# Layer-0 meta-token attention scores: PSUM bank assignment, mask matmul and the gather into SBUF

A Trainium2 kernel in Tile, reviewed for correctness before it was run.

## The reference

~~~python
import jax
import jax.numpy as jnp
from jax import lax
import numpy as np
D_MODEL = 1024
BATCH = 1
SEQ = 256
DEPTH = 2
N_META = 16
LRU_WIDTH = 512
LRU_HEADS = 8
LRU_HEAD_DIM = LRU_WIDTH // LRU_HEADS
CONV_WIDTH = 4
LRU_C = 8.0
MLA_HEADS = 8
Q_LORA = 384
KV_LORA = 256
QK_NOPE = 64
QK_ROPE = 32
QK_DIM = QK_NOPE + QK_ROPE
V_DIM = 64
MLA_WIDTH = MLA_HEADS * V_DIM
ROPE_THETA = 10000.0
ATTN_BLOCK = 128
D_MIX = LRU_WIDTH + MLA_WIDTH
SPLIT_1 = LRU_WIDTH
SPLIT_2 = 2 * LRU_WIDTH
SPLIT_3 = 2 * LRU_WIDTH + Q_LORA
SPLIT_4 = 2 * LRU_WIDTH + Q_LORA + KV_LORA
D_IN = 2 * LRU_WIDTH + Q_LORA + KV_LORA + QK_ROPE
PEER_HEADS = 8
N_KEYS = 128
N_EXPERTS = N_KEYS * N_KEYS
PEER_TOPK = 16
D_QUERY = 256
D_SUBKEY = D_QUERY // 2
PEER_CHUNK = 128
EPS = 1e-6
NEG_INF = -1e30
kernel_name = "hymba_rglru_mla_peer_trunk"
def rms_norm(x, g):
    xf = x.astype(jnp.float32)
    y = xf * lax.rsqrt(jnp.mean(xf * xf, axis=-1, keepdims=True) + EPS)
    return (y * g.astype(jnp.float32)).astype(x.dtype)
def rope(x, pos):
    half = x.shape[-1] // 2
    freq = ROPE_THETA ** (-jnp.arange(half, dtype=jnp.float32) / half)
    ang = pos[:, None] * freq[None, :]
    cos = jnp.cos(ang)[:, None, :]
    sin = jnp.sin(ang)[:, None, :]
    xf = x.astype(jnp.float32)
    x1, x2 = xf[..., :half], xf[..., half:]
    return jnp.concatenate([x1 * cos - x2 * sin, x2 * cos + x1 * sin], axis=-1).astype(x.dtype)
def causal_conv(x, w, b):
    T = x.shape[1]
    xp = jnp.pad(x, ((0, 0), (CONV_WIDTH - 1, 0), (0, 0)))
    out = xp[:, 0:T] * w[0]
    for k in range(1, CONV_WIDTH):
        out = out + xp[:, k:k + T] * w[k]
    return out + b
def rg_lru(xc, wa, ba, wx, bx, lam):
    B, T, W = xc.shape
    xb = xc.reshape(B, T, LRU_HEADS, LRU_HEAD_DIM)
    r = jax.nn.sigmoid(jnp.einsum('bthi,hij->bthj', xb, wa) + ba).reshape(B, T, W)
    i = jax.nn.sigmoid(jnp.einsum('bthi,hij->bthj', xb, wx) + bx).reshape(B, T, W)
    log_a = -LRU_C * r.astype(jnp.float32) * jax.nn.softplus(-lam.astype(jnp.float32))
    a = jnp.exp(log_a)
    mult = jnp.sqrt(-jnp.expm1(2.0 * log_a))
    bterm = mult * (i * xc).astype(jnp.float32)
    def combine(left, right):
        a1, b1 = left
        a2, b2 = right
        return a1 * a2, a2 * b1 + b2
    _, h = lax.associative_scan(combine, (a, bterm), axis=1)
    return h.astype(xc.dtype)
def causal_block_attention(q, k, v):
    B, T, H, _ = q.shape
    n_pad = (-T) % ATTN_BLOCK
    padw = ((0, 0), (n_pad, 0), (0, 0), (0, 0))
    q, k, v = jnp.pad(q, padw), jnp.pad(k, padw), jnp.pad(v, padw)
    Tp = T + n_pad
    nb = Tp // ATTN_BLOCK
    qb = jnp.moveaxis(q.reshape(B, nb, ATTN_BLOCK, H, QK_DIM), 1, 0)
    kpos = jnp.arange(Tp)
    scale = 1.0 / np.sqrt(QK_DIM).astype(np.float32)
    def one_block(args):
        q_blk, b_idx = args
        qpos = b_idx * ATTN_BLOCK + jnp.arange(ATTN_BLOCK)
        s = jnp.einsum('bqhd,bkhd->bhqk', q_blk, k).astype(jnp.float32) * scale
        mask = (kpos[None, :] <= qpos[:, None]) & (kpos[None, :] >= n_pad)
        s = jnp.where(mask[None, None], s, NEG_INF)
        p = jax.nn.softmax(s, axis=-1).astype(v.dtype)
        return jnp.einsum('bhqk,bkhd->bqhd', p, v)
    o = lax.map(one_block, (qb, jnp.arange(nb)))
    o = jnp.moveaxis(o, 0, 1).reshape(B, Tp, H, V_DIM)
    return o[:, n_pad:]
def mla_group(c_q, c_kv, k_r, q_ln_g, w_uq, kv_ln_g, w_ukv, q_hn_g, k_hn_g):
    B, T, _ = c_q.shape
    pos = jnp.arange(T, dtype=jnp.float32)
    q = (rms_norm(c_q, q_ln_g) @ w_uq).reshape(B, T, MLA_HEADS, QK_DIM)
    kv = (rms_norm(c_kv, kv_ln_g) @ w_ukv).reshape(B, T, MLA_HEADS, QK_NOPE + V_DIM)
    k_nope, v = kv[..., :QK_NOPE], kv[..., QK_NOPE:]
    k_rope = jnp.broadcast_to(k_r[:, :, None, :], (B, T, MLA_HEADS, QK_ROPE))
    k = jnp.concatenate([k_nope, k_rope], axis=-1)
    q = rms_norm(q, q_hn_g)
    k = rms_norm(k, k_hn_g)
    q = jnp.concatenate([q[..., :QK_NOPE], rope(q[..., QK_NOPE:], pos)], axis=-1)
    k = jnp.concatenate([k[..., :QK_NOPE], rope(k[..., QK_NOPE:], pos)], axis=-1)
    o = causal_block_attention(q, k, v)
    return o.reshape(B, T, MLA_WIDTH)
def peer(h, wq, subkeys, u, v):
    B, T, D = h.shape
    q = (h @ wq).reshape(B, T, PEER_HEADS, 2, D_SUBKEY)
    s = jnp.einsum('bthpd,pkd->bthpk', q, subkeys).astype(jnp.float32)
    top_s, top_i = lax.top_k(s, PEER_TOPK)
    cand_s = (top_s[..., 0, :, None] + top_s[..., 1, None, :]).reshape(B, T, PEER_HEADS, PEER_TOPK * PEER_TOPK)
    cand_i = (top_i[..., 0, :, None] * N_KEYS + top_i[..., 1, None, :]).reshape(B, T, PEER_HEADS, PEER_TOPK * PEER_TOPK)
    best_s, best_pos = lax.top_k(cand_s, PEER_TOPK)
    experts = jnp.take_along_axis(cand_i, best_pos, axis=-1)
    gates = jax.nn.softmax(best_s, axis=-1).astype(h.dtype)
    n_tok = B * T
    n_chunks = -(-n_tok // PEER_CHUNK)
    pad = n_chunks * PEER_CHUNK - n_tok
    hk = PEER_HEADS * PEER_TOPK
    hf = jnp.pad(h.reshape(n_tok, D), ((0, pad), (0, 0))).reshape(n_chunks, PEER_CHUNK, D)
    ef = jnp.pad(experts.reshape(n_tok, hk), ((0, pad), (0, 0))).reshape(n_chunks, PEER_CHUNK, hk)
    gf = jnp.pad(gates.reshape(n_tok, hk), ((0, pad), (0, 0))).reshape(n_chunks, PEER_CHUNK, hk)
    def one_chunk(args):
        hc, ec, gc = args
        uc = jnp.take(u, ec, axis=0)
        act = jax.nn.gelu(jnp.einsum('cd,ckd->ck', hc, uc), approximate=False)
        vc = jnp.take(v, ec, axis=0)
        return jnp.einsum('ck,ckd->cd', gc * act, vc)
    out = lax.map(one_chunk, (hf, ef, gf)).reshape(n_chunks * PEER_CHUNK, D)
    return out[:n_tok].reshape(B, T, D)
def setup_inputs(seed: int = 0) -> dict:
    key = jax.random.key(seed)
    ks = jax.random.split(key, 32)
    f32 = jnp.float32
    def nrm(k, shape, scale):
        return jax.random.normal(k, shape, f32) * scale
    def gain(k, n):
        return 1.0 + 0.01 * jax.random.normal(k, (DEPTH, n), f32)
    u0 = jax.random.uniform(ks[9], (DEPTH, LRU_WIDTH), f32, 0.9, 0.999)
    a0 = u0 ** (1.0 / LRU_C)
    lru_lambda = jnp.log(a0) - jnp.log1p(-a0)
    return {
        "x": nrm(ks[0], (BATCH, SEQ, D_MODEL), 1.0),
        "meta_tokens": nrm(ks[1], (N_META, D_MODEL), 1.0),
        "mix_norm_g": gain(ks[2], D_MODEL),
        "w_in": nrm(ks[3], (DEPTH, D_MODEL, D_IN), D_MODEL ** -0.5),
        "conv_w": nrm(ks[4], (DEPTH, CONV_WIDTH, LRU_WIDTH), CONV_WIDTH ** -0.5),
        "conv_b": nrm(ks[5], (DEPTH, LRU_WIDTH), 0.01),
        "lru_wa": nrm(ks[6], (DEPTH, LRU_HEADS, LRU_HEAD_DIM, LRU_HEAD_DIM), LRU_HEAD_DIM ** -0.5),
        "lru_ba": nrm(ks[7], (DEPTH, LRU_HEADS, LRU_HEAD_DIM), 0.01),
        "lru_wx": nrm(ks[8], (DEPTH, LRU_HEADS, LRU_HEAD_DIM, LRU_HEAD_DIM), LRU_HEAD_DIM ** -0.5),
        "lru_bx": nrm(ks[10], (DEPTH, LRU_HEADS, LRU_HEAD_DIM), 0.01),
        "lru_lambda": lru_lambda,
        "q_lora_norm_g": gain(ks[11], Q_LORA),
        "w_uq": nrm(ks[12], (DEPTH, Q_LORA, MLA_HEADS * QK_DIM), Q_LORA ** -0.5),
        "kv_lora_norm_g": gain(ks[13], KV_LORA),
        "w_ukv": nrm(ks[14], (DEPTH, KV_LORA, MLA_HEADS * (QK_NOPE + V_DIM)), KV_LORA ** -0.5),
        "q_head_norm_g": gain(ks[15], QK_DIM),
        "k_head_norm_g": gain(ks[16], QK_DIM),
        "lru_out_norm_g": gain(ks[17], LRU_WIDTH),
        "attn_out_norm_g": gain(ks[18], MLA_WIDTH),
        "w_out": nrm(ks[19], (DEPTH, D_MIX, D_MODEL), D_MIX ** -0.5),
        "ffn_norm_g": gain(ks[20], D_MODEL),
        "peer_wq": nrm(ks[21], (DEPTH, D_MODEL, PEER_HEADS * D_QUERY), D_MODEL ** -0.5),
        "peer_subkeys": nrm(ks[22], (DEPTH, 2, N_KEYS, D_SUBKEY), D_SUBKEY ** -0.5),
        "peer_u": nrm(ks[23], (DEPTH, N_EXPERTS, D_MODEL), D_MODEL ** -0.5),
        "peer_v": nrm(ks[24], (DEPTH, N_EXPERTS, D_MODEL), D_MODEL ** -0.5),
    }
def reference(x, meta_tokens, mix_norm_g, w_in, conv_w, conv_b, lru_wa, lru_ba, lru_wx, lru_bx,
              lru_lambda, q_lora_norm_g, w_uq, kv_lora_norm_g, w_ukv, q_head_norm_g, k_head_norm_g,
              lru_out_norm_g, attn_out_norm_g, w_out, ffn_norm_g, peer_wq, peer_subkeys, peer_u, peer_v):
    B = x.shape[0]
    meta = jnp.broadcast_to(meta_tokens.astype(x.dtype)[None], (B, N_META, D_MODEL))
    h = jnp.concatenate([meta, x], axis=1)
    for l in range(DEPTH):
        z = rms_norm(h, mix_norm_g[l]) @ w_in[l]
        x_lru = z[..., :SPLIT_1]
        gate = z[..., SPLIT_1:SPLIT_2]
        c_q = z[..., SPLIT_2:SPLIT_3]
        c_kv = z[..., SPLIT_3:SPLIT_4]
        k_r = z[..., SPLIT_4:]
        xc = causal_conv(x_lru, conv_w[l], conv_b[l])
        y_lru = rg_lru(xc, lru_wa[l], lru_ba[l], lru_wx[l], lru_bx[l], lru_lambda[l]) * jax.nn.gelu(gate, approximate=False)
        y_att = mla_group(c_q, c_kv, k_r, q_lora_norm_g[l], w_uq[l], kv_lora_norm_g[l], w_ukv[l],
                          q_head_norm_g[l], k_head_norm_g[l])
        mixed = jnp.concatenate([rms_norm(y_lru, lru_out_norm_g[l]), rms_norm(y_att, attn_out_norm_g[l])], axis=-1)
        h = h + mixed @ w_out[l]
        h = h + peer(rms_norm(h, ffn_norm_g[l]), peer_wq[l], peer_subkeys[l], peer_u[l], peer_v[l])
    return h[:, N_META:]
_drawn_inputs = setup_inputs
def setup_inputs(seed=0):
    import zlib
    import numpy as np
    out = dict(_drawn_inputs(seed))
    spreads = {}
    factors = {'mix_norm_g': 3.805,
     'lru_ba': 8.0,
     'lru_bx': 8.0,
     'q_lora_norm_g': 8.0,
     'kv_lora_norm_g': 6.183,
     'q_head_norm_g': 8.0,
     'k_head_norm_g': 8.0,
     'lru_out_norm_g': 8.0,
     'attn_out_norm_g': 6.972,
     'ffn_norm_g': 8.0,
     'peer_wq': 4.132,
     'peer_subkeys': 4.116,
     'peer_u': 4.571,
     'peer_v': 4.087}
    for name, (base, spread) in spreads.items():
        noise = np.random.default_rng([zlib.crc32(name.encode()), seed]).standard_normal(out[name].shape)
        drawn = base * np.exp(spread * noise) if base else spread * noise
        out[name] = jnp.asarray(drawn.astype(out[name].dtype))
    for name, factor in factors.items():
        out[name] = (out[name] * factor).astype(out[name].dtype)
    return out
~~~

## The kernel before

This version failed with a data race:

~~~text
PsumBankConflict: PSUM bank conflict (core 0): PE WRITE(ps_u_1261) and the earlier PE WRITE(ps_u_1261) both use PSUM bank 2, partitions 0-31, and nothing orders them: the earlier instruction is PE instruction #591 and engine PE is only synchronized with PE instructions through #586. PSUM collision: two Tensor Engine matmuls from different row tiles (stationary operands at SBUF partitions 0 and 64, tiling mode 64x32) write the same PSUM bank quadrant (partitions 0-15 and 0-15) without ordering. The PE array runs different row tiles of one tiling mode concurrently; on trn2 this is NRT error 1004 (PSUM_COLLISION) at 4 or more fp32 columns per matmul and silently wrong sums at 1-2 columns. Order the two with a semaphore wait, or put them on different banks. (neuron-cc's scheduler fences such pairs, in a pass concourse does not run; Tile serializes the accesses to each PSUM bank.)
Prior Instruction I-1262 :  PE Matmult out=[dt.float32@ps_u_1261_set:[[512, 16], [1, 16]]] in=[dt.float32@kg_746_set:[[1088, 64], [1, 16]], dt.float32@qg_768_set:[[1632, 64], [1, 16]]] start_tensor_calc=True stop_tensor_calc=False tile_size=(64, 32) tile_position=(0, 0) 
Current Instruction I-1265 :  PE Matmult out=[dt.float32@ps_u_1261_set+16:[[512, 16], [1, 16]]] in=[dt.float32@kg_746_set+69632:[[1088, 64], [1, 16]], dt.float32@qg_768_set+104448:[[1632, 64], [1, 16]]] start_tensor_calc=True stop_tensor_calc=False tile_size=(64, 32) tile_position=(64, 0) 
~~~

Parts that the change does not touch are left out, as marked.

~~~python
import numpy as np
import concourse.bass as bass
import concourse.tile as tile
from concourse import mybir
F32 = mybir.dt.float32
F32R = mybir.dt.float32r
F16 = mybir.dt.float16
BF16 = mybir.dt.bfloat16
I32 = mybir.dt.int32
U32 = mybir.dt.uint32
AF = mybir.ActivationFunctionType
ALU = mybir.AluOpType
AX = mybir.AxisListType
PSUM = bass.MemoryType.PSUM
L = 2
D = 1024
S = 256
NM = 16
T = NM + S
TN = 128
H = 8
NK = 128
EPS = 1e-6
NEG = -1e30
TT3 = ((0, 128), (128, 128), (144, 128))
QT = ((16, 144), (144, 272))
C_MIX, C_FFN, C_CW, C_CB, C_BA, C_BX, C_LAM = 0, 8, 16, 32, 36, 40, 44
C_QL, C_KVL, C_LO, C_AO, C_QN, C_QR, C_KN, C_KR = 48, 51, 53, 57, 61, 62, 63, 64
NCOL = 65
K_ID, K_COS, K_SIN, K_TRI = 0, 128, 400, 672
K_SQN, K_SQR, K_SKR, K_HS, K_ONE, K_I16, K_VM = 800, 832, 848, 856, 872, 873, 889
NCST = K_VM + 512
N_IN, N_OUT, N_WQ = 14, 8, 16
RING = 96
GSCALE = 1024.0
# ... lines 36 to 101 left out
def trunk(tc, a, out, dbg=None):
    nc = tc.nc
    V, A, P, G = nc.vector, nc.scalar, nc.tensor, nc.gpsimd
# ... lines 105 to 113 left out
    with ctx:
        per = ctx.enter_context(tc.tile_pool(name="per", bufs=1))
        raw_p = ctx.enter_context(tc.tile_pool(name="raw", bufs=3))
        hl_p = ctx.enter_context(tc.tile_pool(name="hl", bufs=2))
        par = ctx.enter_context(tc.tile_pool(name="par", bufs=1))
        psp = ctx.enter_context(tc.tile_pool(name="psp", bufs=2, space=PSUM))
        PB = {"u": 2, "g": 2, "v": 4}
        def ps(tag):
            return psp.tile([128, 512], F32, name="ps_" + tag, tag=tag, bufs=PB[tag])
# ... lines 123 to 136 left out
        PF = 3
        def issue(n):
            while st["dma"] < min(n, len(order)):
                w, l, b = order[st["dma"]]
                t = raw_p.tile([128, D], F32, name="raw", tag="raw")
# ... lines 142 to 144 left out
        def conv(n):
            while st["conv"] < min(n, len(order)):
# ... lines 147 to 149 left out
                hi = hl_p.tile([128, D], F32R, name="hi", tag="hi")
                lo = hl_p.tile([128, D], F32R, name="lo", tag="lo")
# ... lines 152 to 155 left out
        def block(kind, l, b):
# ... lines 157 to 160 left out
            return hls.pop(k)
        def mm3(o, w, xhi, xlo, first=True):
            hi, lo = w
            for c in range(8):
                s = slice(c * 128, c * 128 + 128)
                P.matmul(o, hi[:, s], xhi[:, c], start=first and c == 0, stop=False, skip_group_check=True)
                P.matmul(o, hi[:, s], xlo[:, c], start=False, stop=False, skip_group_check=True)
            for c in range(8):
                s = slice(c * 128, c * 128 + 128)
                P.matmul(o, lo[:, s], xhi[:, c], start=False, stop=c == 7, skip_group_check=True)
        cst = per.tile([128, NCST], F32, name="cst")
        hT = per.tile([128, 8, T], F32, name="hT")
        def split_tiles():
            return per.tile([128, 8, T], F32R, name="hnh", tag="hnh"), per.tile([128, 8, T], F32R, name="hnl", tag="hnl")
        idb = per.tile([128, 128], BF16, name="idb")
        trib = per.tile([128, 128], BF16, name="trib")
        nhalf = per.tile([128, 24], F32, name="nhalf")
# ... lines 178 to 184 left out
        def chan_norm(pool, sq, nch, width, bank="g"):
            sp = ps(bank)
            for k, (t0, w) in enumerate(TT3):
                for c in range(nch):
                    P.matmul(sp[:, k:k + 1], sq[:, c, t0:t0 + w], one, start=c == 0, stop=c == nch - 1, skip_group_check=True)
            ms = pool.tile([128, 3], F32, name="ms", tag="ms")
            rs = pool.tile([128, 3], F32, name="rs", tag="rs")
# ... lines 192 to 206 left out
        def mixing(l, col):
            with tc.tile_pool(name="mix", bufs=1) as mp:
                def mt(shape, dt, name, bufs=1):
                    return mp.tile(shape, dt, name=name, tag=name, bufs=bufs)
# ... lines 211 to 290 left out
                    V.tensor_tensor(out=s, in0=s, in1=sinb, op=ALU.mult)
                    V.tensor_tensor(out=x, in0=x, in1=cosb, op=ALU.mult)
                    V.tensor_tensor(out=x, in0=x, in1=s, op=ALU.add)
                rope(kr)
                kg = mt([128, 4, T], F32, "kg")
                ksq = mt([128, 4, T], F32, "ksq")
                for b in range(4):
                    o = ps("v")[:, :T]
                    for k in range(2):
                        P.matmul(o, ukv[:, k, b * 128:b * 128 + 128], ckn[:, k], start=k == 0, stop=k == 1)
                    A.activation(kg[:, b], o, AF.Copy, scale=col[:, C_KN:C_KN + 1])
                    A.activation(ksq[:, b], o, AF.Square)
                qg = mt([128, 6, T], F32, "qg")
                qsq = mt([128, 6, T], F32, "qsq")
                for b in range(6):
                    o = ps("v")[:, :T]
                    for k in range(3):
                        P.matmul(o, uq[:, k, b * 128:b * 128 + 128], cqn[:, k], start=k == 0, stop=k == 2)
                    cc = C_QN if b < 4 else C_QR
                    A.activation(qg[:, b], o, AF.Copy, scale=col[:, cc:cc + 1])
                    A.activation(qsq[:, b], o, AF.Square)
                    if b == 0:
                        skp = ps("g")
                        for k, (t0, w) in enumerate(TT3):
                            for j in range(5):
                                lt = ksq[:, j, t0:t0 + w] if j < 4 else zs[:, 5, t0:t0 + w]
                                rh = cst[:, K_SQN + 8 * j:K_SQN + 8 * j + 8] if j < 4 else cst[:, K_SKR:K_SKR + 8]
                                P.matmul(skp[:, 8 * k:8 * k + 8], lt, rh, start=j == 0, stop=j == 4, skip_group_check=True)
                        mk = mt([128, 3, 8], F32, "mk")
                        rk = mt([128, 3, 8], F32, "rk")
                        V.tensor_scalar(out=mk.rearrange("p a b -> p (a b)"), in0=skp[:, 0:24], scalar1=1.0 / 96, scalar2=EPS, op0=ALU.mult, op1=ALU.add)
                        pow_rstd(rk.rearrange("p a b -> p (a b)"), mk.rearrange("p a b -> p (a b)"), 24)
                v = mt([128, 3, 512], F32, "v")
                ckm = mt([128, 2, 128], F32, "ckm")
                for c in range(2):
                    V.tensor_copy(ckm[:, c].rearrange("p (h t) -> p h t", h=8), bc(ckn[:, c, 0:16], 1, 8))
                for k, (t0, w) in enumerate(((0, 16), (16, 128), (144, 128))):
                    o = ps("v")
                    for c in range(2):
                        lt = ckm[:, c] if k == 0 else ckn[:, c, t0:t0 + w]
                        P.matmul(o, lt, ukv[:, c, 512:1024], start=c == 0, stop=c == 1)
                    if k == 0:
                        V.tensor_tensor(out=v[:, 0], in0=o, in1=cst[:, K_VM:K_VM + 512], op=ALU.mult)
                    else:
                        A.activation(v[:, k], o, AF.Copy)
                krh = mt([128, 2, T], F32, "krh")
                o = ps("g")
                for k, (t0, w) in enumerate(TT3):
                    P.transpose(o[:8, t0:t0 + w], rk[:, k], ident)
                rkT = mt([8, T], F32, "rkT")
                V.tensor_copy(rkT, o[:8, :T])
                for b in range(6):
                    o = ps("g")
                    P.matmul(o[:, :T], sel[:, b], rkT)
                    if b < 4:
                        V.tensor_tensor(out=kg[:, b], in0=kg[:, b], in1=o[:, :T], op=ALU.mult)
                    else:
                        V.tensor_tensor(out=krh[:, b - 4], in0=kr, in1=o[:, :T], op=ALU.mult)
                for b in range(2):
                    rope(qg[:, 4 + b])
                ri = mt([128, 2, 4, T], F32, "ri")
                for c in range(4):
                    for k, wg in enumerate((wa, wx)):
                        o = ps("v")[:, :T]
                        P.matmul(o, wg[:, c], xc[:, c])
                        A.activation(ri[:, k, c], o, AF.Tanh, scale=0.5, bias=hb[:, 4 * k + c:4 * k + c + 1])
                sqp = ps("g")
                qtl = ((16, 128), (144, 128)) + (((0, 16),) if l == 0 else ())
                for k, (t0, w) in enumerate(qtl):
                    for j in range(6):
                        rh = cst[:, K_SQN + 8 * j:K_SQN + 8 * j + 8] if j < 4 else cst[:, K_SQR + 8 * (j - 4):K_SQR + 8 * (j - 4) + 8]
                        P.matmul(sqp[:w, 8 * k:8 * k + 8], qsq[:, j, t0:t0 + w], rh, start=j == 0, stop=j == 5, skip_group_check=True)
                mq = mt([128, 3, 8], F32, "mq")
                rq = mt([128, 2, 3, 8], F32, "rq")
                mqf = mq.rearrange("p a b -> p (a b)")
                sets = [(128, 0, 16)] + ([(16, 16, 24)] if l == 0 else [])
                for n, c0, c1 in sets:
                    V.tensor_scalar(out=mqf[:n, c0:c1], in0=sqp[:n, c0:c1], scalar1=1.0 / 96, scalar2=EPS, op0=ALU.mult, op1=ALU.add)
                    pow_rstd(mqf[:n, c0:c1], mqf[:n, c0:c1], c1 - c0)
                    for k, f in enumerate((1.0, -1.0)):
                        V.tensor_scalar(out=rq[:, k].rearrange("p a b -> p (a b)")[:n, c0:c1], in0=mqf[:n, c0:c1], scalar1=f / float(np.sqrt(np.float32(96.0))), scalar2=None, op0=ALU.mult)
                at = mt([128, 4, T], F32, "at")
                tn = mt([128, 4, T], F32, "tn")
                bt = mt([128, 4, T], F32, "bt")
                for c in range(4):
                    th = ri[:, 0, c]
                    A.activation(at[:, c], th, AF.Tanh, scale=c4[:, 2, c:c + 1], bias=c4[:, 2, c:c + 1])
                    A.activation(tn[:, c], th, AF.Tanh, scale=c4[:, 1, c:c + 1], bias=c4[:, 1, c:c + 1])
                    A.activation(th, th, AF.Exp, scale=c4[:, 1, c:c + 1], bias=c4[:, 1, c:c + 1])
                def lru():
                    for c in range(4):
                        V.scalar_tensor_tensor(out=at[:, c], in0=ri[:, 0, c], scalar=1.0, in1=at[:, c], op0=ALU.add, op1=ALU.mult)
                        V.tensor_scalar(out=at[:, c], in0=at[:, c], scalar1=1.0, scalar2=None, op0=ALU.add)
                        V.tensor_tensor(out=bt[:, c], in0=at[:, c], in1=at[:, c], op=ALU.mult)
                        V.scalar_tensor_tensor(out=bt[:, c], in0=bt[:, c], scalar=1.0, in1=tn[:, c], op0=ALU.add, op1=ALU.mult)
                        V.scalar_tensor_tensor(out=ri[:, 1, c], in0=ri[:, 1, c], scalar=1.0, in1=xc[:, c], op0=ALU.add, op1=ALU.mult)
                        yield
                    for c in range(4):
                        A.activation(bt[:, c], bt[:, c], AF.Sqrt, scale=-0.25)
                        V.tensor_tensor(out=bt[:, c], in0=bt[:, c], in1=ri[:, 1, c], op=ALU.mult)
                        V.tensor_tensor_scan(out=tn[:, c], data0=at[:, c], data1=bt[:, c], initial=0.0, op0=ALU.mult, op1=ALU.add)
                        V.tensor_tensor(out=tn[:, c], in0=tn[:, c], in1=gg[:, c], op=ALU.mult)
                        A.activation(bt[:, c], tn[:, c], AF.Square)
                        yield
                lg = lru()
                mh, ml = split_tiles()
                if l:
                    V.memset(ksq[:, :, 0:16], 0.0)
                    V.tensor_copy(mh[:, 4:8, 0:16], ksq[:, :, 0:16])
                    V.tensor_copy(ml[:, 4:8, 0:16], ksq[:, :, 0:16])
                ob = mt([128, 2, 512], F32, "ob")
                oss = mt([128, 4], F32, "oss")
                V.memset(oss, 1.0)
                def att_out(n, O, rsum, k, t0):
                    on = ob[:n, k % 2]
                    V.tensor_tensor(out=on.rearrange("p (h d) -> p h d", h=8), in0=O[:n].rearrange("p (h d) -> p h d", h=8), in1=bc(rsum, 2, 64), op=ALU.mult)
                    o2 = mt([128, 512], F32, "o2", 2)[:n]
                    A.activation(o2, on, AF.Square, accum_out=oss[:n, k:k + 1])
                    V.tensor_scalar(out=oss[:n, k:k + 1], in0=oss[:n, k:k + 1], scalar1=1.0 / 512, scalar2=EPS, op0=ALU.mult, op1=ALU.add)
                    pow_rstd(oss[:n, k:k + 1], oss[:n, k:k + 1], 1)
                    A.activation(o2, on, AF.Copy, scale=oss[:n, k:k + 1])
                    tp = ps("g")
                    for c in range(4):
                        P.transpose(tp[:, c * n:c * n + n], o2[:, c * 128:c * 128 + 128], ident[:n, :n])
                    for c in range(4):
                        g = col[:, C_AO + c:C_AO + c + 1]
                        A.activation(mh[:, 4 + c, t0:t0 + n], tp[:, c * n:c * n + n], AF.Copy, scale=g)
                        V.scalar_tensor_tensor(out=ml[:, 4 + c, t0:t0 + n], in0=tp[:, c * n:c * n + n], scalar=g, in1=mh[:, 4 + c, t0:t0 + n].bitcast(F32), op0=ALU.mult, op1=ALU.subtract)
                for k, (q0, q1) in enumerate(QT):
                    Pm = mt([128, 8, T], F32, "sq")
                    mx = mt([128, 8], F32, "mx", 2)
                    sm = mt([128, 8], F32, "sm", 2)
                    O = ps("v")
                    Ss = {}
                    def score(h):
                        s_ = ps("u")
                        Ss[h] = s_
                        r, rr = 64 * (h % 2), 32 * (h % 4)
                        P.matmul(s_[:, :q1], qg[r:r + 64, h // 2, q0:q1], kg[r:r + 64, h // 2, 0:q1], start=True, stop=False, skip_group_check=True)
                        P.matmul(s_[:, :q1], qg[rr:rr + 32, 4 + h // 4, q0:q1], krh[rr:rr + 32, h // 4, 0:q1], start=False, stop=False, skip_group_check=True, tile_position=(rr, 0))
                        P.matmul(s_[:, q0:q1], idb, trib, start=False, stop=True, skip_group_check=True)
                    def soft(h):
                        s_ = Ss[h]
                        V.reduce_max(out=mx[:, h:h + 1], in_=s_[:, :q1], axis=AX.X)
                        V.tensor_tensor(out=mx[:, h:h + 1], in0=mx[:, h:h + 1], in1=rq[:, 1, k, h:h + 1], op=ALU.mult)
                        A.activation(Pm[:, h, :q1], s_[:, :q1], AF.Exp, scale=rq[:, 0, k, h:h + 1], bias=mx[:, h:h + 1], accum_out=sm[:, h:h + 1])
                    def pv(h):
                        nt = k + 1
                        tp = ps("g")
                        for i in range(nt):
                            P.transpose(tp[:, i * 128:i * 128 + 128], Pm[:, h, 16 + i * 128:144 + i * 128], ident)
                        pt = mt([128, 256], F32, "pt", 2)
                        V.tensor_copy(pt[:, :nt * 128], tp[:, :nt * 128])
                        for i in range(nt):
                            P.matmul(O[:, h * 64:h * 64 + 64], pt[:, i * 128:i * 128 + 128], v[:, 1 + i, h * 64:h * 64 + 64], start=h == 0 and i == 0, stop=False, skip_group_check=True)
                    score(0)
                    score(1)
                    for h in range(8):
                        soft(h)
                        if h + 2 < 8:
                            score(h + 2)
                        if h:
                            pv(h - 1)
                        next(lg, None)
                    pv(7)
                    pmc = mt([128, 8, 16], F32, "pmc", 2)
                    V.tensor_copy(pmc, Pm[:, :, 0:16])
                    tp = ps("g")
                    P.transpose(tp[:, 0:128], pmc.rearrange("p a b -> p (a b)"), ident)
                    pt = mt([128, 256], F32, "pt", 2)
                    V.tensor_copy(pt[:, :128], tp[:, :128])
                    P.matmul(O, pt[:, :128], v[:, 0], start=False, stop=True, skip_group_check=True)
                    V.reciprocal(sm, sm)
                    att_out(128, O, sm, k, q0)
                if l == 0:
                    s_ = ps("u")
                    for h in range(8):
                        r, rr = 64 * (h % 2), 32 * (h % 4)
                        w = s_[:16, h * 16:h * 16 + 16]
                        P.matmul(w, qg[r:r + 64, h // 2, 0:16], kg[r:r + 64, h // 2, 0:16], start=True, stop=False, skip_group_check=True)
                        P.matmul(w, qg[rr:rr + 32, 4 + h // 4, 0:16], krh[rr:rr + 32, h // 4, 0:16], start=False, stop=False, skip_group_check=True, tile_position=(rr, 0))
                        P.matmul(w, idb[0:16, 0:16], trib[0:16, 0:16], start=False, stop=True, skip_group_check=True)
                    mx = mt([16, 8], F32, "mx0")
                    sm = mt([16, 8], F32, "sm0")
                    p0 = mt([16, 8, 16], F32, "p0")
                    sv = s_[:16, :128].rearrange("p (h k) -> p h k", h=8)
                    V.tensor_reduce(out=mx, in_=sv, axis=AX.X, op=ALU.max)
                    V.tensor_tensor(out=p0, in0=sv, in1=bc(mx, 2, 16), op=ALU.subtract)
                    V.tensor_tensor(out=p0, in0=p0, in1=bc(rq[:16, 0, 2], 2, 16), op=ALU.mult)
                    A.activation(p0, p0, AF.Exp)
                    V.tensor_reduce(out=sm, in_=p0, axis=AX.X, op=ALU.add)
                    V.reciprocal(sm, sm)
                    tp = ps("g")
                    P.transpose(tp[:, 0:16], p0.rearrange("p a b -> p (a b)"), ident[:16, :16])
                    pt = mt([128, 256], F32, "pt", 2)
                    V.tensor_copy(pt[:, :16], tp[:, :16])
                    O = ps("v")
                    P.matmul(O[:16], pt[:, :16], v[:, 0], start=True, stop=True)
                    att_out(16, O, sm, 2, 0)
                for _ in lg:
                    pass
                rb = chan_norm(mp, bt, 4, 512)
                for c in range(4):
                    t = mt([128, T], F32, "nt", 2)
                    V.scalar_tensor_tensor(out=t, in0=tn[:, c], scalar=col[:, C_LO + c:C_LO + c + 1], in1=rb, op0=ALU.mult, op1=ALU.mult)
                    A.activation(mh[:, c], t, AF.Copy)
                    V.tensor_tensor(out=ml[:, c], in0=t, in1=mh[:, c], op=ALU.subtract)
                for b in range(N_OUT):
                    w = block("w_out", l, b)
                    o = ps("u")[:, :T]
                    mm3(o, w, mh, ml)
                    V.tensor_tensor(out=hT[:, b], in0=hT[:, b], in1=o, op=ALU.add)
        def topk16(pool, src, nh, n, tv, ti):
            w = pool.tile([128, n], F32, name="tkw", tag="tkw%d" % n, bufs=2)
            V.max(out=tv[:, 0:8], in_=src)
            V.max_index(out=ti[:, 0:8], in_max=tv[:, 0:8], in_values=src)
            V.match_replace(out=w, in_to_replace=tv[:, 0:8], in_values=src, imm_value=-3.0e38)
            V.max(out=tv[:, 8:16], in_=w)
            V.max_index(out=ti[:, 8:16], in_max=tv[:, 8:16], in_values=w)
        def select_idx(pool, tv, ti, nh, scale, names):
            bv = pool.tile([128, nh, 16], F32, name="bv", tag="bv%d" % nh)
            bp = pool.tile([128, nh, 16], U32, name="bp", tag="bp%d" % nh)
            for h in range(nh):
                cd = pool.tile([128, 256], F32, name="cd", tag="cd", bufs=2)
                V.tensor_tensor(out=cd.rearrange("p (a b) -> p a b", a=16), in0=bc(tv[:, h, 0], 2, 16), in1=bc(tv[:, h, 1], 1, 16), op=ALU.add)
                topk16(pool, cd, 1, 256, bv[:, h], bp[:, h])
                yield 2.2
            tf = pool.tile([128, nh, 2, 16], F32, name="tf", tag="tf%d" % nh)
            V.tensor_copy(tf, ti)
            ab = pool.tile([128, 2, nh, 16], I32, name="ab", tag="ab%d" % nh)
            V.tensor_single_scalar(out=ab[:, 0], in_=bp.bitcast(I32), scalar=4, op=ALU.logical_shift_right)
            V.tensor_single_scalar(out=ab[:, 1], in_=bp.bitcast(I32), scalar=15, op=ALU.bitwise_and)
            af = pool.tile([128, 2, nh, 16], F32, name="af", tag="af%d" % nh)
            V.tensor_copy(af, ab)
            yield 0.8
            ix = pool.tile([128, 2, nh, 16], F32, name="ix", tag="ix%d" % nh)
            i16 = cst[:, K_I16:K_I16 + 16]
            for k in range(2):
                for h in range(nh):
                    eq = pool.tile([128, 16, 16], F32, name="eq", tag="eq", bufs=2)
                    V.tensor_tensor(out=eq, in0=bc(af[:, k, h], 2, 16), in1=bc(i16, 1, 16), op=ALU.is_equal)
                    V.tensor_tensor(out=eq, in0=eq, in1=bc(tf[:, h, k], 1, 16), op=ALU.mult)
                    V.tensor_reduce(out=ix[:, k, h], in_=eq, axis=AX.X, op=ALU.add)
                    yield 1.0
            sm = pool.tile([128, nh], F32, name="gsm", tag="gsm%d" % nh)
            ga = pool.tile([128, nh, 16], F32, name="ga", tag="ga%d" % nh)
            V.tensor_tensor(out=ga, in0=bv, in1=bc(bv[:, :, 0], 2, 16), op=ALU.subtract)
            A.activation(ga, ga, AF.Exp)
            V.tensor_reduce(out=sm, in_=ga, axis=AX.X, op=ALU.add)
            V.reciprocal(sm, sm)
            if scale != 1.0:
                V.tensor_scalar(out=sm, in0=sm, scalar1=scale, scalar2=None, op0=ALU.mult)
            V.tensor_tensor(out=ga, in0=ga, in1=bc(sm, 2, 16), op=ALU.mult)
            names["ga"], names["ix"] = ga, ix
            yield 1.0
        def peer(l, col, sk):
            with tc.tile_pool(name="peer", bufs=1) as pp:
                hnh, hnl = split_tiles()
                act = pp.tile([128, RING, S], F32, name="act")
                iota = pp.tile([128, 128, 16], F16, name="iota")
                G.iota(iota, pattern=[[1, 128], [0, 16]], base=0, channel_multiplier=0, allow_small_or_imprecise_dtypes=True)
                sq = act[:, 0:9].rearrange("p a b -> p (a b)")[:, 0:8 * T].rearrange("p (c t) -> p c t", c=8)
                tmpf = act[:, 9:18].rearrange("p a b -> p (a b)")[:, 0:8 * T].rearrange("p (c t) -> p c t", c=8)
                norm_split(pp, hT, sq, lambda c: tmpf[:, c], lambda c: col[:, C_FFN + c:C_FFN + c + 1], hnh, hnl)
                if l == 0:
                    hn16 = pp.tile([128, 8, 16], F32, name="hn16")
                    V.tensor_copy(hn16, tmpf[:, :, 0:16])
                sc = act[:, RING - 16:RING].rearrange("p a b -> p (a b)").rearrange("p (t h q k) -> p t h q k", t=2, h=8, q=2)
                tv = [pp.tile([128, 8, 2, 16], F32, name="tv%d" % t) for t in range(2)]
                ti = [pp.tile([128, 8, 2, 16], U32, name="ti%d" % t) for t in range(2)]
                q16 = pp.tile([128, 2, 8, 16], F32, name="q16")
                i1T = pp.tile([128, S], F16, name="i1T")
                i2T = pp.tile([128, S], F16, name="i2T")
                gh = pp.tile([128, S], F16, name="gh")
                gl = pp.tile([128, S], F16, name="gl")
                bgq = []
                def pump(budget):
                    while budget > 0 and bgq:
                        try:
                            budget -= next(bgq[0])
                        except StopIteration:
                            bgq.pop(0)
                def drain(g):
                    while g in bgq:
                        try:
                            next(bgq[0])
                        except StopIteration:
                            bgq.pop(0)
                def top_head(t, h):
                    for q in range(2):
                        topk16(pp, sc[:, t, h, q], 1, 128, tv[t][:, h, q], ti[t][:, h, q])
                        yield 1.0
                def dense_sel(t):
                    r = {}
                    yield from select_idx(pp, tv[t], ti[t], 8, GSCALE, r)
                    for k, srct in enumerate((r["ix"][:, 0], r["ix"][:, 1], r["ga"])):
                        tp = ps("g")
                        P.transpose(tp[:, 0:128], srct.rearrange("p a b -> p (a b)"), ident)
                        s = slice(t * 128, t * 128 + 128)
                        if k < 2:
                            V.tensor_copy((i1T, i2T)[k][:, s], tp[:, 0:128])
                        else:
                            V.tensor_copy(gh[:, s], tp[:, 0:128])
                            V.tensor_tensor(out=gl[:, s], in0=tp[:, 0:128], in1=gh[:, s], op=ALU.subtract)
                        yield 0.3
                def gates(hf):
                    made, mults = [], []
                    def onehot(b):
                        s = slice(b * 16, b * 16 + 16)
                        oa = pp.tile([128, 128, 16], F16, name="oa", tag="oa", bufs=2)
                        ob = pp.tile([128, 2, 64, 16], F16, name="ob", tag="ob", bufs=2)
                        oe = pp.tile([128, 64, 16], F16, name="oe", tag="oe")
                        V.tensor_tensor(out=oa, in0=iota, in1=bc(i1T[:, s], 1, 128), op=ALU.is_equal)
                        V.tensor_tensor(out=oe, in0=iota[:, 64 * hf:64 * hf + 64], in1=bc(i2T[:, s], 1, 64), op=ALU.is_equal)
                        V.tensor_tensor(out=ob[:, 0], in0=oe, in1=bc(gh[:, s], 1, 64), op=ALU.mult)
                        V.tensor_tensor(out=ob[:, 1], in0=oe, in1=bc(gl[:, s], 1, 64), op=ALU.mult)
                        return oa, ob
                    def mm(b, oa, ob):
                        r = []
                        for s in range(2):
                            g = ps("g")
                            for t in range(8):
                                for k in range(2):
                                    P.matmul(g[:, t * 64:t * 64 + 64], oa[:, :, s * 8 + t], ob[:, k, :, s * 8 + t], start=t == 0 and k == 0, stop=t == 7 and k == 1, skip_group_check=True)
                            r.append(g)
                        return r
                    def mult(b, gs):
                        for s, g in enumerate(gs):
                            t0 = b * 16 + s * 8
                            j0 = 64 * hf
                            while j0 < 64 * hf + 64:
                                j1 = min(64 * hf + 64, (j0 // RING + 1) * RING)
                                av = act[:, j0 % RING:j0 % RING + j1 - j0, t0:t0 + 8]
                                gv = g.rearrange("p (t j) -> p j t", t=8)[:, j0 - 64 * hf:j1 - 64 * hf]
                                V.scalar_tensor_tensor(out=av, in0=av, scalar=1.0 / GSCALE, in1=gv, op0=ALU.mult, op1=ALU.mult)
                                j0 = j1
                    prev = None
                    for b in range(17):
                        cur = None
                        if b < 16:
                            cur = onehot(b)
                        yield 3.0
                        if prev is not None:
                            gs = mm(b - 1, *prev)
                            yield 0.01
                            mult(b - 1, gs)
                            yield 1.3
                        prev = cur
                def sparse():
                    sp = ps("g")
                    for q in range(2):
                        P.matmul(sp[:, q * 128:q * 128 + 128], q16[:, q].rearrange("p h t -> p (h t)"), sk[:, q], start=q == 0, stop=True, skip_group_check=True)
                    s0 = pp.tile([128, 2, 128], F32, name="s0")
                    A.activation(s0, sp[:, 0:256].rearrange("p (q k) -> p q k", q=2), AF.Copy)
                    tv0 = pp.tile([128, 1, 2, 16], F32, name="tvs")
                    ti0 = pp.tile([128, 1, 2, 16], U32, name="tis")
                    for q in range(2):
                        topk16(pp, s0[:, q], 1, 128, tv0[:, 0, q], ti0[:, 0, q])
                        yield 1.0
                    r = {}
                    yield from select_idx(pp, tv0, ti0, 1, 1.0, r)
                    ef = pp.tile([128, 16], F32, name="ef")
                    ei = pp.tile([128, 16], I32, name="ei")
                    V.scalar_tensor_tensor(out=ef, in0=r["ix"][:, 1, 0], scalar=128.0, in1=r["ix"][:, 0, 0], op0=ALU.mult, op1=ALU.add)
                    V.tensor_copy(ei, ef)
                    ha = per.tile([128, 2, D], F32, name="ha", tag="hnh")
                    gt = per.tile([128, 2, D], F32, name="gt", tag="hnl")
# ... lines 658 to 665 left out
                    dot = pp.tile([128, 16], F32, name="dot")
                    GD = 1
# ... lines 668 to 690 left out
                    for c in range(8):
                        P.matmul(tp[:, c * 16:c * 16 + 16], acc[:, c * 128:c * 128 + 128], cst[:, K_HS:K_HS + 16], start=c == 0, stop=True, skip_group_check=True)
                    yield 0.01
                    V.tensor_tensor(out=hT[:, :, 0:16], in0=hT[:, :, 0:16], in1=tp[:, 0:128].rearrange("p (c t) -> p c t", c=8), op=ALU.add)
                    yield 0.3
                for h in range(8):
                    qT = pp.tile([128, 2, T], F32, name="qT", tag="oa", bufs=2)
# ... lines 698 to 706 left out
                    for t in range(2):
                        for q in range(2):
                            s = t * 2 + q
                            P.matmul(o[:, s * 128:s * 128 + 128], qT[:, q, 16 + t * 128:144 + t * 128], sk[:, q], start=s == 0, stop=True, skip_group_check=True)
                    A.activation(sc[:, :, h].rearrange("p t q k -> p t (q k)"), o.rearrange("p (t k) -> p t k", t=2), AF.Copy)
                    for t in range(2):
# ... lines 713 to 720 left out
                def wsplit(j):
                    r = j % RING
                    wh = pp.tile([128, S], F32R, name="wh", tag="wh", bufs=2)
                    wl = pp.tile([128, S], F32R, name="wl", tag="wl", bufs=2)
# ... lines 725 to 727 left out
                for kind, _, j in uv_order(l):
# ... lines 729 to 743 left out
                    else:
# ... lines 745 to 755 left out
                        for c in range(8):
                            o = pv[c // 2][:, (c % 2) * S:(c % 2) * S + S]
                            s = slice(c * 128, c * 128 + 128)
                            P.matmul(o, hi[:, s], wh, start=j == 0 and c % 2 == 0, stop=False, skip_group_check=True)
                            P.matmul(o, hi[:, s], wl, start=False, stop=False, skip_group_check=True)
                        for c in range(8):
                            o = pv[c // 2][:, (c % 2) * S:(c % 2) * S + S]
                            s = slice(c * 128, c * 128 + 128)
                            P.matmul(o, lo[:, s], wh, start=False, stop=j == NK - 1, skip_group_check=True)
                        pump(1.0)
                while bgq:
# ... lines 767 to 769 left out
        with tc.manual_schedule():
            dma(hT, a["xT"])
            dma(cst, a["cst"])
            V.tensor_copy(idb, ident)
            V.tensor_copy(trib, cst[:, K_TRI:K_TRI + 128])
            V.memset(nhalf, -0.5)
            for l in range(L):
                col = par.tile([128, NCOL], F32, name="col", tag="col", bufs=2)
                sk = par.tile([128, 2, 128], F32, name="sk", tag="sk", bufs=2)
# ... lines 779 to 785 left out
def build(arrays, dbg=False):
    import concourse.bacc as bacc
    nc = bacc.Bacc("TRN2", target_bir_lowering=False, num_devices=1)
    aps = {k: nc.dram_tensor(k, v.shape, F32, kind="ExternalInput").ap() for k, v in arrays.items()}
    out = nc.dram_tensor("outT", (128, 8, S), F32, kind="ExternalOutput").ap()
    d = {"h%d" % l: nc.dram_tensor("h%d" % l, (128, 8, T), F32, kind="ExternalOutput").ap() for l in range(L)} if dbg else None
# ... lines 792 to 802 left out
~~~

## The change

The 16-row meta-token attention of layer 0 computes eight small score blocks that used to share one PSUM bank. Heads now go to four banks by `h % 4`, so that every bank is written from one 64-row tile and one 32-row tile of the PE array only. The mask matmul contracts over all 128 partitions, which takes it out of the 32-row tiling mode. Four copies then collect the scores into an SBUF tile in head order, and the softmax reads that tile as before.

~~~diff
--- before.py
+++ after.py
@@ -462,19 +462,21 @@
                     P.matmul(O, pt[:, :128], v[:, 0], start=False, stop=True, skip_group_check=True)
                     V.reciprocal(sm, sm)
                     att_out(128, O, sm, k, q0)
                 if l == 0:
-                    s_ = ps("u")
+                    s4 = [ps("v") for _ in range(4)]
                     for h in range(8):
                         r, rr = 64 * (h % 2), 32 * (h % 4)
-                        w = s_[:16, h * 16:h * 16 + 16]
+                        w = s4[h % 4][:16, h // 4 * 16:h // 4 * 16 + 16]
                         P.matmul(w, qg[r:r + 64, h // 2, 0:16], kg[r:r + 64, h // 2, 0:16], start=True, stop=False, skip_group_check=True)
                         P.matmul(w, qg[rr:rr + 32, 4 + h // 4, 0:16], krh[rr:rr + 32, h // 4, 0:16], start=False, stop=False, skip_group_check=True, tile_position=(rr, 0))
-                        P.matmul(w, idb[0:16, 0:16], trib[0:16, 0:16], start=False, stop=True, skip_group_check=True)
+                        P.matmul(w, idb[:, 0:16], trib[:, 0:16], start=False, stop=True, skip_group_check=True)
                     mx = mt([16, 8], F32, "mx0")
                     sm = mt([16, 8], F32, "sm0")
                     p0 = mt([16, 8, 16], F32, "p0")
-                    sv = s_[:16, :128].rearrange("p (h k) -> p h k", h=8)
+                    sv = mt([16, 8, 16], F32, "sv")
+                    for h in range(4):
+                        V.tensor_copy(sv.rearrange("p (a b) k -> p b a k", b=4)[:, h], s4[h][:16, :32].rearrange("p (a k) -> p a k", a=2))
                     V.tensor_reduce(out=mx, in_=sv, axis=AX.X, op=ALU.max)
                     V.tensor_tensor(out=p0, in0=sv, in1=bc(mx, 2, 16), op=ALU.subtract)
                     V.tensor_tensor(out=p0, in0=p0, in1=bc(rq[:16, 0, 2], 2, 16), op=ALU.mult)
                     A.activation(p0, p0, AF.Exp)
~~~

## The check

The check is the build for the chip, then a run in the instruction-level simulator with its race detector on. The run must end, and the outputs must be finite and agree with the reference within bounds. The ways it can end:

A. it passes
B. a data race: two accesses to the same memory (SBUF, PSUM or DRAM) that nothing orders, a PSUM bank conflict among them
C. a semaphore race: a wait that different increments can meet, or an increment or clear that is not ordered with a wait and can change what the wait sees
D. deadlock or hang: instructions wait on each other for ever, whether the build finds the cycle, the simulator stops, or the run times out
E. NaN or inf turns up in an output or on the way
F. wrong values: finite, but they differ from the reference by more than the check allows
G. a read of memory that was never written or still holds another tile's data, or an access out of bounds
H. the build refuses the kernel: no space, an operand or instruction that the hardware rules do not allow, or a check of the builder such as low-precision accumulation
I. the chip stops the program with an error

## The review, before the run

**PE row tiles per bank (the reported failure).** Head h uses rows `r = 64 * (h % 2)` for the K=64 matmul and `rr = 32 * (h % 4)` for the K=32 matmul, and writes `s4[h % 4]`. Bank by bank:
- `s4[0]`: heads 0 and 4, r=0, rr=0.
- `s4[1]`: heads 1 and 5, r=64, rr=32.
- `s4[2]`: heads 2 and 6, r=0, rr=64.
- `s4[3]`: heads 3 and 7, r=64, rr=96.

Within a bank each of the modes 64x32 and 32x32 therefore has a single row tile. The old mask matmul had K=16. That is mode 32x32 at row 0, and it would have met rr=32, 64 and 96 in banks 1 to 3. `idb[:, 0:16]` with `trib[:, 0:16]` has K=128, whose mode has only one row tile.

Mixed modes in one bank remain, for example 64-row at 64 and then 32-row at 32. `score(h)` does the same with 128 output columns. It precedes this block in program order, and the detector did not stop there. The reported conflict concerns row tiles "of one tiling mode". The 128x32 mode is already used by `P.matmul(sqp[:w, ...], qsq[:, j, t0:t0 + w], ...)` with w=16.

**Accumulation flags.** Heads h and h+4 share a bank, and both open with `start=True`. Per the Trainium skill's "PSUM — Partial Sum Buffer", this clears the written-bits of the whole bank for that quadrant but leaves the data. Head h's three matmuls are all issued before head h+4's first, so no open group loses its partial sum. Columns 0:16 keep their finished values.

**Slots of tag "v".** `PB["v"]` is 4 and `s4` takes all four. The last earlier holders are the two `O` tiles and two gate tiles. Their readers (`att_out`'s `tensor_tensor`, the Tanh activations) all come earlier in the program. The later `O = ps("v")` needs one slot back. `s4[0]` has its last read in `V.tensor_copy(...)`, before the transpose and the `O` matmul. No cycle arises. Total PSUM stays at 2+2+4 = 8 banks.

**PE against VectorE.** Each copy depends on all writes of its own `s4[h]`. While it reads one bank, PE can at most be writing other banks. `O` re-enters a bank only after that slot's release. Tile generates these waits.

**Mask values.** `idb[:, 0:16].T @ trib[:, 0:16]` gives `trib[0:16, 0:16]`. Rows 16 to 127 are multiplied by zeros and are finite, so no NaN appears.

**Layout of `sv`.** `"p (a b) k -> p b a k"` with b=4 indexed `[:, h]` selects heads a*4+h, for a=0 and 1. The source columns `a*16+k` match `h // 4 * 16`. Four copies of 2x16 fill all 8x16 elements, and each `s4[h][:16, :32]` is fully written first. The read is fp32 from PSUM with one PSUM operand.

**SBUF space.** `sv` adds 512 bytes per partition to the `mix` pool. A count of the visible tiles puts this phase near 195 to 200 KB against roughly 213 KB, although some allocations are out of view. The `peer` phase looks tighter and is unchanged.

**Softmax.** `tensor_reduce`, the subtraction and the `rq[:16, 0, 2]` scaling see the same shapes and values as before. The transposes that follow use K=16 at row 0 only.

**Least trust.** The earlier run stopped inside layer 0's mixing. `sparse`, `gates`, the second layer and the final comparison therefore have no evidence from that run. Their visible matmuls outside `score` contract over 128 partitions, except `P.matmul(o[:, :T], sel[:, b], rkT)`, which contracts over 8 at row 0 only, so no further row-tile clash shows. A value error in that part cannot be ruled out from the text. Within the change, the mixed-mode sequence in one bank deserves the closest look, and `score` covers it.

Chances: A 74%, B 8%, C 1%, D 2%, E 2%, F 8%, G 2%, H 2%, I 1%.

Forecast: A

## The result

The version passed the check.

## Why

The failing run fixes the starting point. It names two matmuls in one PSUM bank, from "stationary operands at SBUF partitions 0 and 64, tiling mode 64x32". Their outputs start at `ps_u_1261_set` and `ps_u_1261_set+16`, so they are the first matmuls of heads 0 and 1, written side by side in one `ps("u")` tile. Both come from PE, and nothing made the second wait for the first.

**Row tiles per bank.** The new target is `w = s4[h % 4][:16, h // 4 * 16:h // 4 * 16 + 16]`. With `r, rr = 64 * (h % 2), 32 * (h % 4)`, heads h and h+4 have the same `r` and the same `rr`. The four banks hold (r, rr) = (0, 0), (64, 32), (0, 64) and (64, 96). Each tiling mode has one row tile per bank, so the reported kind of pair does not occur.

Splitting by `h % 2` would have cured only the K=64 matmuls. Heads 0 and 2 would share a bank with `rr` 0 and 64 in the 32-row mode (not run).

**The mask matmul.** The old form, `idb[0:16, 0:16]`, has K=16 and sits at row 0. By its size it falls in the 32-row mode. In banks 1 to 3 it would follow the `rr` = 32, 64 or 96 matmul in the same bank, with no wait between them (not run). `P.matmul(w, idb[:, 0:16], trib[:, 0:16], ...)` uses all 128 rows. The identity picks rows 0 to 15 of `trib`, so the mask values are unchanged. The rows multiplied by zero must be finite, and the pass agrees with that.

**Two groups in one bank.** Head h+4 opens with `start=True` in a bank that already holds head h. That clears written-bits and leaves the data. All three matmuls of head h are issued before head h+4 begins, so no later add of head h meets a cleared bit. Moving the three matmuls into separate loops over h would have made the K=32 matmul of heads 0 to 3 overwrite the K=64 partial sum instead of adding to it (not run).

**Slots.** `s4` takes exactly the four slots of `PB["v"]`. In code order the last reads of the earlier "v" tiles come first, then the eight heads, then the four copies, then the first write of the next `O = ps("v")`. The `O` write waits for a release that stands earlier in the code.

One tile per head would need eight. The fifth tile's first write would wait for a slot whose holder is read, in code order, only after the head loop. Unless a copy could be scheduled ahead of that write, this is a deadlock (not run).

**Gather.** `sv.rearrange("p (a b) k -> p b a k", b=4)[:, h]` addresses heads h and h+4, the pair that bank h holds. Swapping `a` and `b` inside the parentheses would permute heads and give finite wrong numbers (not run).

**Not settled.** No run separates the bank split from the mask change, so the need for the second rests on reading. The passing run shows that the detector accepts a 64-row and then a 32-row matmul in one bank. It does not show whether it counts them as ordered or never compares across modes. Everything after the earlier stop, the second layer included, is vouched for by the passing run alone: its race detector and its final comparison.

## On a chip

The Trainium skill's PSUM page reports measured collisions for row tiles of one tiling mode, but the AWS guidance it quotes says without that limit that different row tiles may not access one bank at the same time. In `s4[1]` and `s4[2]` the 64-row and 32-row tiles occupy disjoint rows (64 to 127 with 32 to 63, and 0 to 63 with 64 to 95), so whether such a pair can overlap and collide on a chip is left open; `score` has the same pattern. No chip run is shown.

## The review in hindsight

The forecast was right. The step that decided it was listing `r` and `rr` for each of the four banks and finding one row tile per mode in each. The second was seeing that the old K=16 mask matmul would, by its size, have clashed with `rr` = 32, 64 and 96 even after the split (not run).

The mixed-mode doubt was closed with the tool's words "of one tiling mode" and with `score`, which precedes this block and had not stopped the failing run. That supports what the detector reports and does not prove what the array does.

The SBUF figure of "195 to 200 KB against roughly 213 KB" could not be established from the visible code. The build's acceptance settled that the tiles fit, not the figure.

## What to carry to other kernels

When small-K matmuls at different start partitions write one PSUM bank, list the row tile and tiling mode of every matmul per bank, short mask or bias matmuls included. Where two row tiles of one mode meet in one bank and quadrant without ordering, move one to another bank, widen one to all 128 rows as the mask matmul here, or put a semaphore wait or an explicit drain between the two. One row tile per mode is what this check accepted; it does not prove that row tiles of different modes in one bank are safe on a chip, so list those pairs too and order them or separate them where that can be done. After spreading outputs over more banks, count the tag's slots against the tiles held at once, each until its last read, and check that no group in a shared bank and quadrant is still open when another opens with `start=True`.
